# A change to a kernel

A Trainium2 kernel in raw Bass. Each change is traced through the code before it is run; then its result is given, and at the end why.

## The inputs

From the reference program:

~~~python
D_MODEL = 1024
BATCH = 1
SEQ = 512
DEPTH = 1
GRID_W = 64
HEAD_DIM = 64
N_HEADS_DIL = 8
N_HEADS_NA = 8
WIDTH_DIL = N_HEADS_DIL * HEAD_DIM
WIDTH_NA = N_HEADS_NA * HEAD_DIM
DIL_PATTERNS = ((128, 1), (512, 4), (2048, 16))
QUERY_BLOCK = 64
NA_ROWS_MAX = 8
NA_COLS = 16
T5_BUCKETS = 32
T5_MAX_DISTANCE = 1024
D_FF = 2816
CONV_WIDTH = 3
RMS_EPS = 1e-6
IN_SPLITS = (WIDTH_DIL, WIDTH_DIL, WIDTH_DIL, WIDTH_NA, WIDTH_NA, WIDTH_NA, D_MODEL, D_MODEL)
IN_COLS = sum(IN_SPLITS)
DEPTH_2 = 2
CTX_LEN = 256
N_BRANCH = 3
BRANCH_W = 1024
Q_BLOCK = 128
EPS = 1e-6
ROPE_BASE = 10000.0
NEG_INF = -1e30
MLA_HEADS = 8
MLA_NOPE = 64
MLA_ROPE = 32
MLA_V = 128
MLA_Q_RANK = 384
MLA_KV_RANK = 256
DIFF_HEADS = 8
DIFF_HD = 64
DIFF_V = 2 * DIFF_HD
SWA_HEADS = 16
SWA_KV_HEADS = 4
SWA_GROUP = SWA_HEADS // SWA_KV_HEADS
SWA_HD = 64
WINDOW = 128
D_IN = sum(IN_SPLITS_2)
_drawn_inputs = setup_inputs
def setup_inputs(seed=0):
    out = dict(first_inputs(seed))
    for name, value in second_inputs(seed + 1).items():
        if name != "x":
            out[name + "_2"] = value
    return out
def setup_inputs(seed=0):
    import zlib
    import numpy as np
    out = dict(_drawn_inputs(seed))
    spreads = {}
    factors = {'g_mix': 8.0,
     'g_ffn': 3.898,
     'conv_b': 8.0,
     'g_final': 2.714,
     'b_mod_2': 5.188,
     'norm_g_2': 5.635,
     'mla_q_norm_2': 8.0,
     'mla_kv_norm_2': 8.0,
     'diff_lq1_2': 2.911,
     'diff_lk1_2': 8.0,
     'diff_lk2_2': 6.283,
     'diff_subln_2': 8.0,
     'swa_sink_2': 8.0,
     'final_norm_2': 2.865}
    for name, (base, spread) in spreads.items():
        noise = np.random.default_rng([zlib.crc32(name.encode()), seed]).standard_normal(out[name].shape)
        drawn = base * np.exp(spread * noise) if base else spread * noise
        out[name] = __import__('jax').numpy.asarray(drawn.astype(out[name].dtype))
    for name, factor in factors.items():
        out[name] = (out[name] * factor).astype(out[name].dtype)
    return out
~~~

## The kernel

This version passes the check below. Parts that the changes do not touch are left out, as marked.

~~~python
import math
from contextlib import ExitStack
import numpy as np
import concourse.bass as bass
from concourse import mybir
F32 = mybir.dt.float32
F32R = mybir.dt.float32r
ACT = mybir.ActivationFunctionType
ALU = mybir.AluOpType
AXX = mybir.AxisListType.X
D = 1024
NK = D // 128
# ... lines 13 to 70 left out
class Stage:
    def __init__(self, kind, **kw):
        self.kind = kind
        self.p = kw
        self.base = {}
# ... lines 76 to 78 left out
        self.base = dict(base)
# ... lines 80 to 85 left out
def plan():
# ... lines 87 to 89 left out
    st += [Stage("merge", name="mix", subs=2, ctx=False), Stage("out", name="first", ctx=False)]
    st += [Stage("norm", what="h2", nk=8, size=D, ctx=False), Stage("up"), Stage("down")]
    st += [Stage("norm", what="gfinal", nk=8, size=D, ctx=False, rows=True)]
    for l in range(2):
# ... lines 94 to 99 left out
        st += [Stage("merge", name="merge", r=0, subs=1, ctx=cq, l=l)]
        st += [Stage("units", name="diff", n=8, nh=4, nn=0, subs=1, items=2 * ni, chunks=nc, unroll=1, **com)]
        st += [Stage("merge", name="merge", r=1, subs=1, ctx=cq, l=l)]
        st += [Stage("swapre", **com)]
        st += [Stage("units", name="swa", n=8, nh=2, nn=0, subs=1, items=2 * ni, chunks=nc, unroll=1, **com)]
        st += [Stage("merge", name="merge", r=2, subs=1, ctx=cq, l=l)]
# ... lines 106 to 111 left out
    keys = ("h n square added square_mm rstd scaled high low_row lat_sq lat_ss lat_rs lat_ri lat_sp lat_n rinv spread fin down_ev x_t mm_ev rope_in rope_mm roped q_mm k_mm k_out q_out kv_ev kv_low vt_in vt_mm v_ev z_ev tanh scores maxed exped normed "
# ... lines 113 to 116 left out
    for i, s in enumerate(st):
        s.base = dict(now)
        s.index = i
        k = s.kind
# ... lines 121 to 130 left out
        elif k == "units":
# ... lines 132 to 136 left out
            if s["name"] in ("dil", "na"):
                add(s, vt_in=n, vt_mm=n, v_ev=n, bias=n * (16 if s["name"] == "dil" else 64), mod_copy=n * s["nn"], mod_sum=n * s["nn"])
            if s["name"] == "mla":
                add(s, q_mm=n, q_out=n, kv_ev=n, kv_low=n, v_ev=n, z_ev=n, tanh=n, rope_mm=n, roped=n)
            if s["name"] == "diff":
                add(s, vt_in=n, vt_mm=n, v_ev=n, z_ev=n, tanh=n, rope_mm=2 * n, roped=2 * n, q_out=n, o_sq=n, o_ss=n, o_rs=n)
            if s["name"] == "swa":
                add(s, z_ev=n, tanh=n, rope_mm=n, roped=n)
        elif k == "merge":
            add(s, h=16 * s["subs"], tanh=8 * s["subs"], merged=8 * s["subs"], y_low=8, y_high=8, y_round=4)
# ... lines 147 to 175 left out
def program(nc, w, out, scratch_t5, scratch_na, rows_t5, rows_na):
    stages, totals = plan()
    ctx = ExitStack()
    with ctx:
# ... lines 180 to 182 left out
        HR = sb("h_high", [128, NK, TOK], F32R)
        HL = sb("h_low", [128, NK, TOK], F32R)
# ... lines 185 to 214 left out
        MOD = sb("mod", [128, 96, 2])
# ... lines 216 to 234 left out
        PS = ctx.enter_context(nc.psum_tensor("ps", [128, 4096], F32))
        def bank(b, n=512, lo=0):
# ... lines 237 to 257 left out
        S = {k: sem("s_" + k) for k in totals if k not in ("h", "n")}
# ... lines 259 to 261 left out
        s_low = sem("s_wlow")
# ... lines 263 to 294 left out
        def cnt(s, key, t, per, off):
            return t * per + (s.base[key] + off)
        def slot(s, ring, off):
            return (s.base[ring] + off) % 2
        def half(s, ring, t, per, off):
            assert per % 2 == 0 or isinstance(t, int)
            if isinstance(t, int):
                return (t * per + s.base[ring] + off) // 2
            return t * (per // 2) + (s.base[ring] + off) // 2
        def load_split(sp, s, t, per, off, parts):
            if not isinstance(t, int) or s.base["h"] + t * per + off >= 2:
                sp.wait_ge(s_low, cnt(s, "h", t, per, off - 1))
            k = slot(s, "h", off) if not isinstance(t, int) else (s.base["h"] + t * per + off) % 2
# ... lines 308 to 311 left out
        def load_plain(sp, s, t, per, off, parts):
            if not isinstance(t, int) or s.base["n"] + t * per + off >= 2:
                sp.wait_ge(s_n, cnt(s, "n", t, per, off - 1))
            k = slot(s, "n", off) if not isinstance(t, int) else (s.base["n"] + t * per + off) % 2
# ... lines 316 to 365 left out
        def sp_stage(sp, s):
            k, l = s.kind, s["l"]
# ... lines 368 to 408 left out
            elif k == "merge":
                if s["subs"] == 2:
                    def body(t, u, i):
                        for j in range(2):
                            if not (isinstance(i, int) and i + j == 0):
# ... lines 414 to 446 left out
        def raw_slot(s, t, per, off):
            return (s.base["h"] + t * per + off) % 2 if isinstance(t, int) else slot(s, "h", off)
        def act_high(act, s, t, per, off, nk=NK):
            k = raw_slot(s, t, per, off)
            g = s.base["h"] + off + (t * per if isinstance(t, int) else 2)
            if s["h_end"] is not None and isinstance(t, int) and g >= s["h_end"]:
# ... lines 453 to 457 left out
        def dve_low(dve, s, t, per, off, nk=NK):
            k = raw_slot(s, t, per, off)
            g = s.base["h"] + off + (t * per if isinstance(t, int) else 2)
            if s["h_end"] is not None and isinstance(t, int) and g >= s["h_end"]:
# ... lines 462 to 466 left out
        def split_steps(pe, s, t, per, off, m, groups, high=HR, low=HL, k0=0, nk=NK, ready=None, since=0):
            k = raw_slot(s, t, per, off)
            pe.wait_ge(s_low, cnt(s, "h", t, per, off + 1))
            last = None
            for lo, n, ps in groups:
                for kc in range(nk):
                    if ready is not None and lo == 0:
                        pe.wait_ge(S[ready], s.base[ready] - since + k0 + kc + 1)
                    trio = [(WR[:, k, kc, 0:m], high[:, k0 + kc, lo:lo + n]), (WR[:, k, kc, 0:m], low[:, k0 + kc, lo:lo + n]),
                            (WL[:, k, kc, 0:m], high[:, k0 + kc, lo:lo + n])]
                    for j, (a, b) in enumerate(trio):
                        last = mm(ps, a, b, start=kc == 0 and j == 0, stop=kc == nk - 1 and j == 2)
                    if kc < nk - 1 or lo != groups[-1][0]:
                        yield
            last.then_inc(s_h, 1)
            yield
        def pe_split(*a, **kw):
            for _ in split_steps(*a, **kw):
                pass
# ... lines 486 to 510 left out
        def few(steps, n):
            for _ in range(n):
# ... lines 513 to 521 left out
        def mod_block(pe, s, t, per, off, c, b, at=0):
# ... lines 523 to 525 left out
        def act_mod(act, s, t, per, off, b, at=0):
            act.wait_ge(s_n, cnt(s, "n", t, per, off + 1))
            act.activation(MP[:, :], bank(b, 128, at), ACT.Copy).then_inc(S["mod_copy"], 1)
        def plain_slot(s, t, per, off):
            return (s.base["n"] + t * per + off) % 2 if isinstance(t, int) else slot(s, "n", off)
# ... lines 531 to 534 left out
        def tgroups(b, ctxq, m=128):
            g = [(0, LAT, PS[0:m, 512 * b:512 * b + 512])]
            if ctxq:
                g.append((LAT, CTX, PS[0:m, 512 * b + 512:512 * b + 768]))
            return g
# ... lines 540 to 627 left out
        def done_by(s, n_side, group):
            groups = s["items"] // (2 if paired(s) else 1)
            if s["name"] == "mla":
                return min(max(n_side - TAIL, 0) * (group + 1) // (groups - 1), max(n_side - TAIL, 0))
            return max(n_side - TAIL, 0) * (group + 1) // groups
        def pe_scores(pe, s, t, u, i, sub, side, n_side):
            per, n = s["unroll"] * s["subs"], s["items"]
            size = 2 if paired(s) else 1
            pe.wait_ge(S["y"], cnt(s, "y", t, per, u * s["subs"] + sub))
            its = items_of(s, i, sub)
            for group in range(n // size):
                o = (u * s["subs"] + sub) * n + group * size
                if group * size >= 2:
                    freed = s["first"] or "mask" in its[group * size - 1]
                    key = "maxed" if freed else "exped"
                    pe.wait_ge(S[key], cnt(s, key, t, per * n, o - 2 + size))
                here = [(its[group * size + e], 2048 + 1024 * ((group * size + e) % 2)) for e in range(size)]
                mms = here[0][0]["mms"]
                for g, (lo, nn, k0) in enumerate(mms):
                    for e, (qx, kx) in enumerate(TERMS):
                        for it, b in here:
                            r = it["rows"]
                            last = mm(PS[:, b + lo:b + lo + nn], qx[r, it["q"]:it["q"] + 128], kx[r, k0:k0 + nn], start=e == 0,
                                      stop=e == 2, skip_group_check=True)
                            if e == 2 and g == len(mms) - 1:
                                last.then_inc(S["scores"], 1)
                few(side, done_by(s, n_side, group) - (done_by(s, n_side, group - 1) if group else 0))
            for _ in side:
                pass
        def act_exps(act, s, t, u, i, sub, splits, after=lambda idx: None):
# ... lines 658 to 672 left out
        def dve_softmax(dve, s, t, u, i, sub, splits, after=lambda idx: None):
# ... lines 674 to 762 left out
        def pe_values(pe, s, t, u, i, sub, beside=lambda: None, side=iter(()), first=0, n_side=1):
            n, per, cq = s["chunks"], s["unroll"] * s["subs"], s["cq"]
            chs = chunks_of(s, i, sub)
            po = u * s["subs"] + sub
            def turn(c):
                for j, tile in enumerate(chs[c][0]):
                    b = 2048 + 1024 * (c % 2) + 128 * j
                    last = nc.tensor.transpose(PS[:, b:b + 128], tile, ident[:, :])
                last.then_inc(S["transposed"], 1)
            def product(c):
                tiles, v, o, start, stop = chs[c]
                key = "pt_act" if c % 2 == 0 else "pt_dve"
                pe.wait_ge(S[key], cnt(s, key, t, per * n // 2, po * n // 2 + c // 2 + 1))
                last = mm(o, v, PT[:, c % 2, 0:128 * len(tiles)], start=start, stop=stop, skip_group_check=True)
                if c == n - 1 and not (cq and s["name"] in SCALED_LAST):
                    last.then_inc(S["o_done"], 1)
            if s["name"] in SCALED_LAST:
                pe.wait_ge(S["exped"], cnt(s, "exped", t, per * s["items"], (po + 1) * s["items"]))
            else:
                pe.wait_ge(S["normed"], cnt(s, "normed", t, per * s["items"], (po + 1) * s["items"]))
            if s["name"] != "swa":
                pe.wait_ge(S["v_ev"], cnt(s, "v_ev", t, s["unroll"], u + 1))
            turn(0)
            for c in range(1, n):
                turn(c)
                if c == 1:
                    beside()
                product(c - 1)
                if c - 1 >= first:
                    few(side, n_side)
            if s["name"] in SCALED_LAST:
                spread_inverses(pe, s, t, u)
            product(n - 1)
            if s["name"] in SCALED_LAST and cq:
                spread_context(pe, s)
# ... lines 798 to 800 left out
        def pe_twin_values(pe, s, t, u, i, beside=lambda: None, side=iter(()), free=lambda: None):
            n, per = s["chunks"], s["unroll"]
            chs = chunks_of(s, i, 0)
            def turn(c):
                if c == 1:
                    free()
                for j in range(2):
                    tiles = chs[c][j][0]
                    dst = turned(s, c, j, 128 * len(tiles))[0]
                    for e, tile in enumerate(tiles):
                        last = nc.tensor.transpose(dst[:, 128 * e:128 * e + 128], tile, ident[:, :])
                    last.then_inc(S["transposed"], 1)
            def product(c):
                pe.wait_ge(S["pt_act"], cnt(s, "pt_act", t, per * n, u * n + c + 1))
                pe.wait_ge(S["pt_dve"], cnt(s, "pt_dve", t, per * n, u * n + c + 1))
                for j in range(2):
                    tiles, v, o, start, stop = chs[c][j]
                    last = mm(o, v, turned(s, c, j, 128 * len(tiles))[1], start=start, stop=stop, skip_group_check=True)
                if c == n - 1 and not (s["cq"] and s["name"] in SCALED_LAST):
                    last.then_inc(S["o_done"], 1)
            if s["name"] in SCALED_LAST:
                pe.wait_ge(S["exped"], cnt(s, "exped", t, per * s["items"], (u + 1) * s["items"]))
            else:
                pe.wait_ge(S["normed"], cnt(s, "normed", t, per * s["items"], (u + 1) * s["items"]))
            if s["first"]:
                pe.wait_ge(S["v_ev"], cnt(s, "v_ev", t, s["unroll"], u + 1))
            turn(0)
            for c in range(1, n):
                turn(c)
                if c == 1:
                    beside()
                product(c - 1)
                next(side, None)
            if s["name"] in SCALED_LAST:
                spread_inverses(pe, s, t, u)
            product(n - 1)
            if s["name"] in SCALED_LAST and s["cq"]:
                spread_context(pe, s)
        def evac_twin(eng, s, t, u, i, j, after=lambda c: None):
# ... lines 840 to 849 left out
        def evac_pt(eng, s, t, u, i, sub, which, after=None):
# ... lines 851 to 868 left out
        def qk_steps(pe, s, t, u, i, ahead):
            name, cq, ui = s["name"], s["cq"], s["unroll"]
            if ahead and name != "swa":
                pe.wait_ge(S["v_ev"], cnt(s, "v_ev", t, ui, u))
            if name == "swa" and ahead:
                pe.wait_ge(S["roped"], cnt(s, "roped", t, ui, u))
            if name == "mla":
# ... lines 876 to 878 left out
                for lo, n, ps in tgroups(0, cq, 96):
                    for kc in range(3):
# ... lines 881 to 883 left out
                        yield
# ... lines 885 to 889 left out
                for lo, n, ps in tgroups(2, True, 64):
                    for kc in range(2):
                        last = mm(ps, WN[:, k, 288 + 192 * kc:288 + 192 * kc + 64], M[:, 3 + kc, lo:lo + n], start=kc == 0, stop=kc == 1)
                        if lo == 0 or kc == 0:
                            yield
                last.then_inc(S["kv_ev"], 1)
                yield
            elif name == "swa":
                yield from split_steps(pe, s, t, 2, 0, 128, tgroups(0, cq))
            else:
                if s["name"] == "dil" and not ahead:
                    pe_rows_two(pe, s, 3, (tgroups(0, False), tgroups(2, False)), "low_row")
                    return
                yield from split_steps(pe, s, t, s["nh"], 0, 128, tgroups(0, cq))
# ... lines 904 to 907 left out
                yield from split_steps(pe, s, t, s["nh"], 1, 128, tgroups(2, not s["first"]))
# ... lines 909 to 931 left out
        def v_steps(pe, s, t, u, i):
# ... lines 933 to 935 left out
            if s["first"]:
                pe.wait_ge(S["qk_low"], cnt(s, "qk_low", t, ui, u + 1))
                yield from split_steps(pe, s, t, 3, 2, 128, tgroups(0, False))
                return
            if name == "mla":
                pe.wait_ge(S["roped"], cnt(s, "roped", t, ui, u + 1))
                k = plain_slot(s, t, 2, u)
                for lo, n, ps in vgroups(0):
                    for kc in range(2):
                        last = mm(ps, M[:, 3 + kc, lo:lo + 128], WN[:, k, 288 + 192 * kc + 64:288 + 192 * kc + 192], start=kc == 0, stop=kc == 1)
                    if lo < 640:
                        yield
                last.then_inc(s_n, 1)
                yield
            else:
                pe.wait_ge(S["q_out"], cnt(s, "q_out", t, ui, u + 1))
                yield from split_steps(pe, s, t, 4, 2, 128, tgroups(0, True))
# ... lines 953 to 961 left out
        def pe_proj_z(pe, s, t, u, i):
# ... lines 963 to 965 left out
            if name == "mla":
                pe.wait_ge(S["roped"], cnt(s, "roped", t, ui, u + 1))
                pe_split(pe, s, t, 2, u, 128, tgroups(2, s["cq"]))
            elif name == "diff":
                pe_split(pe, s, t, 4, 3, 128, tgroups(2, s["cq"]))
# ... lines 971 to 1077 left out
        def dve_proj_v(dve, s, t, u, i, first=False):
# ... lines 1079 to 1088 left out
            nc.vector.tensor_copy(VB[:, 0:nt, 0:128], PS[:, 0:128 * nt].rearrange("p (a d) -> p a d", d=128)).then_inc(S["v_ev"], 1)
# ... lines 1090 to 1093 left out
        def act_proj_z(act, s, t, u, i):
# ... lines 1095 to 1104 left out
            last.then_inc(S["tanh"], 1)
        def dve_proj_z(dve, s, t, u, i):
# ... lines 1107 to 1111 left out
            dve.wait_ge(S["tanh"], cnt(s, "tanh", t, s["unroll"], u + 1))
# ... lines 1113 to 1116 left out
        def dve_output(dve, s, t, u, i, sub):
# ... lines 1118 to 1147 left out
            for lo, n, b in groups:
                src = EB[:, 0, lo:lo + n] if name == "diff" else PS[r, 512 * b:512 * b + n]
                dst = Y[r, bass.ds(i, 1), lo:lo + n].rearrange("p a t -> p (a t)") if not isinstance(i, int) else Y[r, i, lo:lo + n]
# ... lines 1151 to 1179 left out
        def moved(s):
            m = Stage(s.kind, **s.p)
            m.base = dict(s.base)
            for key, per in (("h", s["nh"]), ("n", s["nn"]), ("v_ev", 1), ("vt_in", 1), ("vt_mm", 1), ("z_ev", 1), ("q_out", 1), ("q_mm", 1), ("rope_in", 1), ("tanh", 1), ("kv_ev", 1), ("kv_low", 1),
# ... lines 1184 to 1193 left out
        def pe_units(pe, s):
            name = s["name"]
            nxt = moved(s)
            def prologue():
                for _ in qk_steps(pe, s, 0, 0, 0, False):
                    pass
                pe_rope(pe, s, 0, 0, name)
                for _ in v_steps(pe, s, 0, 0, 0):
                    pass
                if name == "diff":
                    pe_proj_z(pe, s, 0, 0, 0)
                pe_turn_v(pe, s, 0, 0)
            n_side = side_plan(s)[0]
            nz = 16 if s["cq"] else 8
            def swa_z(t, u, i):
                if i > 0:
                    pe.wait_ge(S["z_ev"], cnt(s, "z_ev", t, 1, u))
                yield from split_steps(pe, s, t, 2, 1, 128, tgroups(2, s["cq"]))
            def swa_side(t, u, i):
                yield from swa_z(t, u, i)
                yield from qk_steps(pe, nxt, t, u, i + 1, True)
            def qkv_steps(t, u, i):
                yield from qk_steps(pe, nxt, t, u, i + 1, True)
                yield from v_steps(pe, nxt, t, u, i + 1)
            def mla_z(t, u, i):
                pe.wait_ge(S["kv_low"], cnt(s, "kv_low", t, 2, u + 1))
                yield from split_steps(pe, s, t, 2, u, 128, tgroups(2, s["cq"]))
            def mla_side(t, u, i):
                yield from mla_z(t, u, i)
                yield from qk_steps(pe, nxt, t, u, i + 1, True)
            def z_taken(t, u):
                pe.wait_ge(S["z_ev"], cnt(s, "z_ev", t, 1, u + 1))
            def mod_col(k):
                i, e = k // s["nn"], k % s["nn"]
                return bank(1, 2, 2 * (4 * i + e + (0 if name == "dil" else 16)) if e < 4 else 64 + 2 * i)
            def mod_flush(k):
                mod_total(pe, s, 0, 0, k, mod_col(k))
            def late_mods(i, blocks):
                for e in blocks:
                    k = s["nn"] * i + e
                    if e >= s["nn"]:
                        continue
                    if k:
                        mod_flush(k - 1)
                    mod_block(pe, s, i, s["nn"], e, 0 if e < 4 else 1, 1, 384)
                    yield
                    yield
            def wait_q(t, u):
                pe.wait_ge(S["qk_low"], cnt(s, "qk_low", t, s["unroll"], u + 1))
            def step(t, u, i):
                wait_q(t, u)
                if name == "swa":
                    pe_scores(pe, s, t, u, i, 0, swa_side(t, u, i), nz + n_side)
                    pe_twin_values(pe, s, t, u, i, lambda: pe_rope(pe, nxt, t, u, name), free=lambda: z_taken(t, u))
                    return
                if name == "diff":
                    pe_scores(pe, s, t, u, i, 0, qkv_steps(t, u, i), n_side)
                    pe_values(pe, s, t, u, i, 0, lambda: pe_rope(pe, nxt, t, u, name))
                    pe_turn_v(pe, nxt, t, u)
                    pe_oss(pe, s, t, u, i)
                    pe_proj_z(pe, nxt, t, u, i + 1)
                    return
                if name == "mla":
                    pe_scores(pe, s, t, u, i, 0, mla_side(t, u, i), nz + n_side)
                    pe_values(pe, s, t, u, i, 0, lambda: pe_rope(pe, nxt, t, u, name))
                    for _ in v_steps(pe, nxt, t, u, i + 1):
                        pass
                    return
                pe_scores(pe, s, t, u, i, 0, qk_steps(pe, nxt, t, u, i + 1, True), n_side)
                values = v_steps(pe, nxt, t, u, i + 1)
                if s["first"]:
                    for _ in late_mods(i, (0,)):
                        pass
                    pe_twin_values(pe, s, t, u, i, side=late_mods(i, (1, 2)))
                else:
                    pe_values(pe, s, t, u, i, 0, lambda: pe_rope(pe, nxt, t, u, name), values, 3)
                for _ in values:
                    pass
                if s["first"]:
                    for _ in late_mods(i, (3,)):
                        pass
                pe_proj_z(pe, nxt, t, u, i + 1)
                pe_turn_v(pe, nxt, t, u)
                if s["first"]:
                    for _ in late_mods(i, (4,)):
# ... lines 1279 to 1290 stand in the diff
                    pe_twin_values(pe, s, t, u, i, side=late_mods(i, (1, 2)))
                    for _ in late_mods(i, (3, 4)):
# ... lines 1293 to 1303 stand in the diff
                    step(i, 0, i)
                epilogue(7, 0, 7)
            else:
                units(pe, s, prologue, step, epilogue)
        def load_bias(act, s, i):
            if s["name"] == "dil":
                src = bass.AP(tensor=scratch_t5.tensor, offset=scratch_t5.offset + 2 * i * 131072 + 128,
                              ap=[[1023, 128], [131072, 2], [1, 896]])
                act.dma_start(BT[:, :, :], src).then_inc(S["bias"], 16)
            else:
                for j in range(2):
                    for hf in range(2):
                        off = scratch_na.offset + (2 * i + j) * 64 * 1920 + (1 - hf) * 128 + 63
                        src = bass.AP(tensor=scratch_na.tensor, offset=off, ap=[[1919, 64], [128, 14], [1, 64]])
                        act.dma_start(BT[64 * hf:64 * hf + 64, j, :].rearrange("p (a c) -> p a c", c=64), src).then_inc(S["bias"], 16)
        def act_units(act, s):
            name = s["name"]
            nxt = moved(s)
            def mla_z(t, u, i, idx):
                if idx == z_group(s):
                    act_proj_z(act, s, t, u, i)
            def swa_z(t, u, i, idx):
                if idx == 2 * z_group(s) + 1:
                    act_proj_z(act, s, t, u, i)
                    act_high(act, nxt, t, 2, 1)
            def prologue():
                if s["first"]:
                    act.wait_ge(*((s_t5, 32) if s["name"] == "dil" else (s_na, 16)))
                    load_bias(act, s, 0)
                    if s["name"] == "dil":
                        act.wait_ge(s_rpb, 32)
                        act.dma_start(scratch_na, rows_na.rearrange("(h a) j -> h (a j)", h=8).unsqueeze(1).to_broadcast([8, 64, 1920])).then_inc(s_na, 16)
                act_proj_qk(act, s, 0, 0, 0, True)
                act_qk_high(act, s, 0, 0, 0)
                act_proj_v(act, s, 0, 0, 0, True)
                if name not in ("mla", "swa"):
                    act_proj_z(act, s, 0, 0, 0)
            def beside(i):
                def after(c):
                    if c in (1, 3):
                        act_mod(act, s, i, s["nn"], (c + 1) // 2, 1, 384)
                return after
            def step(t, u, i):
                def mid(idx):
                    if name == "swa":
                        swa_z(t, u, i, idx)
                    if name == "mla":
                        mla_z(t, u, i, idx)
                    if name == "diff" and idx == side_plan(s)[1] - 1:
                        act_q_out(act, nxt, t, u)
                act_exps(act, s, t, u, i, 0, splits(s, nxt, t, u, 0), mid)
                if s["first"]:
                    load_bias(act, s, i + 1)
                if name == "swa":
                    act_proj_qk(act, nxt, t, u, i + 1)
                    evac_twin(act, s, t, u, i, 0, lambda c: act_qk_high(act, nxt, t, u, i + 1) if c == 3 else None)
                    return
                act_proj_qk(act, nxt, t, u, i + 1)
                if s["first"]:
                    act_mod(act, s, i, s["nn"], 0, 1, 384)
                    evac_twin(act, s, t, u, i, 0, beside(i))
                else:
                    def between(c):
                        if c == 0 and name == "diff":
                            act_proj_v(act, nxt, t, u, i + 1)
                        if c == 2 and name == "diff":
                            act_high(act, nxt, t, 4, 3)
                        if c == 4:
                            act_qk_high(act, nxt, t, u, i + 1)
                    evac_pt(act, s, t, u, i, 0, 0, between)
                if name == "diff":
                    act_osq(act, s, t, u, i)
                else:
                    act_proj_v(act, nxt, t, u, i + 1)
                if s["first"]:
                    for e in range(3, s["nn"]):
                        act_mod(act, s, i, s["nn"], e, 1, 384)
                if name != "mla":
                    act_proj_z(act, nxt, t, u, i + 1)
            def epilogue(t, u, i):
                act_exps(act, s, t, u, i, 0, splits(s, nxt, t, u, 0) if name == "swa" else [])
# ... lines 1385 to 1540 left out
            for tt in range(tiles_of(s["ctx"])):
# ... lines 1542 to 1567 left out
            nt = tiles_of(s["ctx"])
# ... lines 1569 to 1592 left out
            nt = tiles_of(s["ctx"])
# ... lines 1594 to 1619 left out
        def latent_parts(s, g, kc):
            both = g == 1 or s["cq"]
            return [(0, LAT, bank(4 + 2 * g))] + ([(LAT, CTX, bank(5 + 2 * g, CTX))] if both else [])
        def latent_tiles(s, g):
            return tiles_of(g == 1 or s["cq"])
        LROWS = ((0, 1, 2), (3, 4))
        LSQ = PP[:, 0:5 * TOK].rearrange("p (a t) -> p a t", a=5)
        def pe_latent(pe, s, g):
            for kc in LROWS[g]:
                pe.wait_ge(S["lat_sq"], s.base["lat_sq"] + kc + 1)
                for tt in range(latent_tiles(s, g)):
                    last = mm(bank(5 + 2 * g, 2, 256 + 2 * tt), LSQ[:, kc, 128 * tt:128 * tt + 128], ones[:, 0:2], start=kc == LROWS[g][0] and tt == 0,
                              stop=kc == LROWS[g][-1], skip_group_check=True)
            last.then_inc(S["lat_ss"], 1)
        def pe_latent_spread(pe, s, g, base):
            pe.wait_ge(S["lat_ri"], base + g + 1)
            pe_spread(4 + 2 * g, LT2[:, g, :], g == 1 or s["cq"]).then_inc(S["lat_sp"], 1)
        def act_square(act, s, j):
            act.wait_ge(S["mm_ev"], s.base["mm_ev"] + 8 + j + 1)
            n = TOK if j >= 3 or s["cq"] else LAT
            act.activation(LSQ[:, j, 0:n], M[:, j, 0:n], ACT.Square).then_inc(S["lat_sq"], 1)
        def act_latent(act, s, g):
            act.wait_ge(S["lat_ss"], s.base["lat_ss"] + g + 1)
            nt = latent_tiles(s, g)
            sums = bank(5 + 2 * g, 2 * nt, 256).rearrange("p (a e) -> p a e", e=2)
            act.activation(LT2[:, g, 0:nt], sums[:, :, 0], ACT.Sqrt, scale=1.0 / (128 * len(LROWS[g])), bias=EPSB[:, :]).then_inc(S["lat_rs"], 1)
        def dve_latent_inverse(dve, s, g):
            nt = latent_tiles(s, g)
            dve.wait_ge(S["lat_rs"], s.base["lat_rs"] + g + 1)
            nc.vector.reciprocal(LT2[:, g, 0:nt], LT2[:, g, 0:nt]).then_inc(S["lat_ri"], 1)
        def dve_latent(dve, s, g):
            v = nc.vector
            dve.wait_ge(S["lat_sp"], s.base["lat_sp"] + g + 1)
            for kc in LROWS[g]:
                at = (V_QN + 3 * s["l"] + kc) if g == 0 else (V_KVN + 2 * s["l"] + kc - 3)
                for lo, n, ps in latent_parts(s, g, kc):
                    last = v.scalar_tensor_tensor(out=M[:, kc, lo:lo + n], in0=M[:, kc, lo:lo + n], scalar=VT[:, at:at + 1], in1=ps,
                                                  op0=ALU.mult, op1=ALU.mult)
            last.then_inc(S["lat_n"], 1)
            v.drain()
        def pe_stage(pe, s):
            k, l = s.kind, s["l"]
            if k == "setup":
                pe.wait_ge(s_vec, sum_vec)
                for j, n in ((0, 128), (1, 128), (2, 100)):
                    last = nc.tensor.transpose(PS[:, 128 * j:128 * j + n], VROW[0:n, j, :], ident[0:n, 0:n])
                last.then_inc(s_setup, 1)
                pe.wait_ge(s_load, sum_loads)
                pe.wait_ge(s_zero, 2)
                for hf in range(2):
                    last = mm(PS[0:8, 512 * (1 + hf):512 * (2 + hf)], REL[:, :], OH[0:33, 512 * hf:512 * hf + 512], start=True, stop=True)
                last.then_inc(s_t5v, 1)
                for kc in range(NK):
                    if kc >= 4:
                        pe.wait_ge(S["mm_ev"], kc - 3)
                    for a in range(4):
                        last = nc.tensor.transpose(bank(4 + kc % 4, 128, 128 * a), XROWS[a][:, 128 * kc:128 * kc + 128], ident[:, :])
                    last.then_inc(S["x_t"], 1)
            elif k == "mod":
                pe.wait_ge(s_cs, 2)
                def totals_of(g):
                    pe.wait_ge(S["mod_copy"], s.base["mod_copy"] + g + 1)
                    for e in range(4):
                        m = 4 * g + e
                        last = mm(PS[:, 2 * m:2 * m + 2], MPS[:, g % 2, 128 * e:128 * e + 128], PICK[:, :], start=True, stop=True)
                    last.then_inc(S["mod_sum"], 1)
                for g in range(4):
                    pe.wait_ge(s_wmod[g], 16)
                    mod_parts(bank(4 + g), lambda kc: WMOD[:, g, kc, :], 0).then_inc(s_mod, 1)
                    if g:
                        totals_of(g - 1)
                totals_of(3)
            elif k == "norm":
                pe_norm(pe, s)
            elif k == "units":
                pe_units(pe, s)
            elif k == "merge":
                subs = s["subs"]
                nk = 4 if subs == 2 else 8
                def body(t, u, i):
# ... lines 1700 to 1708 stand in the diff
                                 ready="y_high" if isinstance(i, int) and i == 0 else None)
                body(0, 0, 0)
                if subs == 1:
                    body(0, 1, 1)
                with pe.Fori(1, 8 // (2 // subs)) as t:
                    for u in range(2 // subs):
                        body(t, u, t * (2 // subs) + u)
            elif k == "out":
                if s["ctx"]:
                    pe_rows(pe, s)
                def body(t, u, i):
                    if s.base["out_ev"] + u - 1 > 0 or not isinstance(t, int):
                        pe.wait_ge(S["out_ev"], cnt(s, "out_ev", t, 2, u - 1))
                    pe_split(pe, s, t, 2, u, 128, tgroups(2 * u, s["ctx"]), ready="m_low" if isinstance(i, int) and i == 0 else None)
                for u in range(2):
                    body(0, u, u)
                with pe.Fori(1, 4) as t:
                    for u in range(2):
                        body(t, u, t * 2 + u)
            elif k == "up":
                def body(t, u, i):
                    for j in range(2):
                        if not (isinstance(i, int) and i < 2):
                            pe.wait_ge(S["up_ev"], cnt(s, "up_ev", t, 4, 2 * u + j - 3))
                        if isinstance(i, int) and i + j == 0:
                            pe_rows_two(pe, s, 4, (tgroups(0, False), tgroups(1, False)), "low_row")
                        elif not (isinstance(i, int) and i == 0):
                            pe_split(pe, s, t, 4, 2 * u + j, 128, tgroups(2 * u + j, False))
                        if not (isinstance(i, int) and i + j == 0):
                            mod_total(pe, s, t, 4, 2 * u + j - 1, PS[:, bass.ds(i * 4 + (7 * 512 + 2 * j - 2), 2)])
                        mod_block(pe, s, t, 4, 2 * u + j, 1, 6)
                body(0, 0, 0)
                body(0, 1, 1)
                with pe.Fori(1, NF // 2) as t:
                    for u in range(2):
                        body(t, u, t * 2 + u)
                mod_total(pe, s, 0, 0, 43, bank(7, 2, 86))
            elif k == "down":
                for b in range(22):
                    hf, kb = b % 2, b // 2
                    k = (s.base["h"] + b) % 2
                    if b == 0:
                        pe.wait_ge(S["up_ev"], s.base["up_ev"])
                    if b == 1:
                        pe.wait_ge(s_fence["act"], s.index)
                        pe.wait_ge(s_fence["dve"], s.index)
                    pe.wait_ge(S["f_low"], s.base["f_low"] + kb)
                    pe.wait_ge(s_low, s.base["h"] + b + 1)
                    for m in range(4):
                        for a in range(2):
                            fh, fl = f_rows(kb, a)
                            trio = [(WR[:, k, 4 * a + m], fh), (WR[:, k, 4 * a + m], fl), (WL[:, k, 4 * a + m], fh)]
                            for e, (x, y) in enumerate(trio):
                                last = mm(bank(4 * hf + m), x, y, start=kb == 0 and a == 0 and e == 0, stop=kb == 10 and a == 1 and e == 2,
                                          skip_group_check=True)
                    last.then_inc(s_h, 1)
            elif k == "pre":
                pe_rows_two(pe, s, 0, (tgroups(0, s["cq"]), tgroups(2, s["cq"])), "low_row")
                for j in range(2, 6):
                    pe.wait_ge(S["mm_ev"], s.base["mm_ev"] + 8 + j - 1)
                    m = 96 if j == 5 else 128
                    pe_split(pe, s, 0, 0, j, m, tgroups(2 * (j % 2), s["cq"] or j >= 3, m))
                    if j == 3:
                        pe_latent(pe, s, 0)
                    if j == 4:
                        pe_latent_spread(pe, s, 0, s.base["lat_ri"])
                pe.wait_ge(S["mm_ev"], s.base["mm_ev"] + 8 + 6)
                mm(bank(2)[0:96, :], TAB["rot_mla"][:, :], Q[0:96, 0:LAT], start=True, stop=True).then_inc(S["rope_mm"], 1)
                pe_latent(pe, s, 1)
            elif k == "swapre":
                for j in range(4):
                    if j >= 2:
                        pe.wait_ge(S["mm_ev"], s.base["mm_ev"] + 8 + j - 1)
                        pe.wait_ge(S["k_out"], s.base["k_out"] + j - 1)
                    pe_split(pe, s, 0, 0, j, 128, tgroups(2 * (j % 2), True))
                for g in range(4):
                    if g == 0:
                        pe.wait_ge(S["mm_ev"], s.base["mm_ev"] + 8 + 4)
                    mm(bank(4 + g), TAB["rot_hd"][:, :], KB[:, g, 0:LAT], start=True, stop=True).then_inc(S["rope_mm"], 1)
                for e in range(2):
# ... lines 1789 to 1800 left out
        def act_stage(act, s):
            k, l = s.kind, s["l"]
# ... lines 1803 to 1822 left out
            elif k == "merge":
# ... lines 1824 to 1829 left out
                def body(t, u, i):
                    for j in range(subs):
                        off = u * subs + j
                        opens = isinstance(i, int) and i + j == 0
# ... lines 1834 to 1843 left out
                        if s.base["merged"] + off >= 2 or not isinstance(t, int):
# ... lines 1845 to 1847 left out
                        last.then_inc(S["tanh"], 1)
# ... lines 1849 to 1855 left out
            elif k == "out":
# ... lines 1857 to 1860 left out
                def body(t, u, i):
                    act_high(act, s, t, 2, u + 1)
                    if isinstance(i, int) and i == 0:
                        return
                    act.wait_ge(S["out_ev"], cnt(s, "out_ev", t, 2, u))
                    if not isinstance(t, int) or t == 3:
                        act.wait_ge(S["added"], cnt(s, "added", t, 2, u - 3))
                    for big, lo, n in [(XT, 0, LAT)] + ([(CT, LAT, CTX)] if s["ctx"] else []):
                        src = big[:, i - 1, :] if isinstance(i, int) else big[:, bass.ds(i - 1, 1), :].rearrange("p a t -> p (a t)")
                        dst = squares(0, lo, n) if isinstance(i, int) and i == 1 else SQ[:, 1 - u, lo:lo + n]
# ... lines 1871 to 1932 left out
        def dve_stage(dve, s):
            k, l = s.kind, s["l"]
# ... lines 1935 to 1983 left out
            elif k == "merge":
# ... lines 1985 to 1995 left out
                def body(t, u, i):
                    for j in range(subs):
                        off = u * subs + j
                        first = isinstance(i, int) and i + j == 0
# ... lines 2000 to 2005 left out
                        dve.wait_ge(S["tanh"], cnt(s, "tanh", t, 2, off + 1))
# ... lines 2007 to 2012 left out
                        dst = M[:, i, 0:nn] if isinstance(i, int) else M[:, bass.ds(i, 1), 0:nn].rearrange("p a t -> p (a t)")
# ... lines 2014 to 2025 left out
            elif k == "out":
# ... lines 2027 to 2034 left out
                def body(t, u, i):
                    dve_low(dve, s, t, 2, u + 1)
                    dve.wait_ge(s_h, cnt(s, "h", t, 2, u + 1))
                    for lo, n, ps in tgroups(2 * u, s["ctx"]):
# ... lines 2039 to 2041 left out
                        gate = MOD[:, bass.ds(i + g0, 1), c]
                        last = v.scalar_tensor_tensor(out=dst, in0=ps, scalar=gate, in1=dst, op0=ALU.mult, op1=ALU.add)
# ... lines 2044 to 2048 left out
            elif k == "up":
# ... lines 2050 to 2054 left out
                def body(t, u, i):
                    for j in range(2):
# ... lines 2057 to 2068 left out
                        if j == 0 and not (isinstance(i, int) and i == 0):
# ... lines 2070 to 2169 left out
        def fence(eng, me, s):
            eng.drain().then_inc(s_fence[me], 1)
            if me == "pe" and (s.kind in ("pre", "units") or s.kind == "norm" and s["what"] in ("h1", "h2", "layer")):
                return
            if me == "act" and (s.kind == "down" or s["what"] == "gfinal"):
                return
            if me == "pe" and (s["what"] == "gfinal" or s.kind == "up"):
                return
            for other in s_fence:
                if other != me:
                    eng.wait_ge(s_fence[other], s.index + 1)
        block = ctx.enter_context(nc.Block())
        @block.sync
        def _(sp):
            for s in stages:
# ... lines 2185 to 2195 left out
        def _(pe):
            for s in stages:
# ... lines 2198 to 2200 left out
        def _(act):
            for s in stages:
# ... lines 2203 to 2205 left out
        def _(dve):
            for s in stages:
# ... lines 2208 to 2212 left out
def kernel(**inputs):
    import numpy as _np
    import concourse.bacc as _bacc
    from concourse import mybir as _mybir
    from concourse.bass_utils import run_bass_kernel_spmd as _run
# ... lines 2218 to 2223 left out
    for key, a in arrays.items():
        w[key[3:]] = nc.dram_tensor(key, a.shape, _mybir.dt.from_np(a.dtype), kind="ExternalInput").ap()
    out = nc.dram_tensor("out", (1, LAT, D), _mybir.dt.float32, kind="ExternalOutput").ap()
# ... lines 2227 to 2233 left out
~~~

## The check

Each version is built for the chip and then run in the instruction-level simulator with its race detector on. The run must end, and the outputs must be finite and agree with the reference within bounds. A version can fail by a data race, a semaphore race, a deadlock, NaN or inf, wrong values, a read of memory that it has not written, or a refusal by the build. The simulator fills memory that was never written with NaN and refuses most reads of bytes that still belong to an earlier tile.

## Change 1, to the kernel above

~~~diff
--- before.py
+++ after.py
@@ -1279,12 +1279,14 @@
                         pass
             def epilogue(t, u, i):
                 wait_q(t, u)
+                merge = stages[s.index + 1]
+                gate = split_steps(pe, merge, 0, 4, 0, 128, tgroups(0, merge["ctx"])) if merge.kind == "merge" else iter(())
                 if name == "swa":
                     pe_scores(pe, s, t, u, i, 0, swa_z(t, u, i), nz)
                 elif name == "mla":
                     pe_scores(pe, s, t, u, i, 0, mla_z(t, u, i), nz)
                 else:
-                    pe_scores(pe, s, t, u, i, 0, iter(()), 0)
+                    pe_scores(pe, s, t, u, i, 0, gate, 16 if merge["ctx"] else 8)
                 if s["first"]:
                     for _ in late_mods(i, (0,)):
                         pass
@@ -1293,11 +1295,13 @@
                         pass
                     mod_flush(s["nn"] * s["n"] - 1)
                 elif name == "swa":
-                    pe_twin_values(pe, s, t, u, i, free=lambda: z_taken(t, u))
+                    pe_twin_values(pe, s, t, u, i, side=gate, free=lambda: z_taken(t, u))
                 else:
-                    pe_values(pe, s, t, u, i, 0)
+                    pe_values(pe, s, t, u, i, 0, side=gate, n_side=3)
                 if name == "diff":
                     pe_oss(pe, s, t, u, i)
+                for _ in gate:
+                    pass
             if name == "swa":
                 prologue()
                 for i in range(7):
@@ -1700,9 +1704,9 @@
                     for j in range(subs):
                         off = u * subs + j
                         gb = j if subs == 2 else 0
-                        if s.base["tanh"] + off > 0 or not isinstance(t, int):
+                        if not (isinstance(i, int) and i + j == 0):
                             pe.wait_ge(S["tanh"], cnt(s, "tanh", t, 2, off if subs == 2 else u))
-                        pe_split(pe, s, t, 4, 2 * off, 128, tgroups(gb, s["ctx"]))
+                            pe_split(pe, s, t, 4, 2 * off, 128, tgroups(gb, s["ctx"]))
                         if s.base["merged"] + off > 0:
                             pe.wait_ge(S["merged"], cnt(s, "merged", t, 2, off))
                         pe_split(pe, s, t, 4, 2 * off + 1, 128, tgroups(2 + gb, s["ctx"]), high=YH, low=YL, k0=4 * gb, nk=nk,
~~~

### Trace

1. The hunks in order.
 - Epilogue: `gate` is `split_steps` for the following merge, h block 0, into `tgroups(0, merge["ctx"])`, which is bank 0 and also bank 1 columns 0..255 with context. It touches s_low, s_h, WR, WL, HR and HL. If the next stage is not a merge, it is empty.
 - `pe_scores` in the dil, na and diff epilogues takes `gate` as its side work, with 8 or 16 as the side count.
 - `pe_twin_values` (swa) and `pe_values` (mla, diff) take `gate` as their side work. A drain loop follows.
 - Merge PE body: for i + j == 0 the tanh wait and the block 0 `pe_split` go away. Other trips keep both.

2. Is block 0 issued exactly once? In the merge, `body(0, 0, 0)` with j = 0 skips it. For mix (subs = 2), j = 1 has off = 1 and still issues block 2 into `tgroups(1)`. In the Fori, i is not an int, so the new condition is true. The gate uses t = 0, per 4, off 0, so it waits for s_low at base h + 1 and increments s_h once. `few` and `for _ in gate` share one generator, so a drained gate yields nothing more. `last.then_inc(s_h, 1)` runs once per merge, provided a units stage precedes it. The printed order has merge after diff and after swa. The plan lines before mix and before the mla merge are left out.

3. Does the s_h order still match the ring? In swa, `swa_z` (block 1 of head 7) is the side of `pe_scores`, and `for _ in side: pass` empties it before the values start the gate. In mla the same holds for `mla_z`. In diff, z of head 7 was issued by `pe_proj_z(pe, nxt, ...)` in step 6. For dil and na, `v_steps` for head 7 was drained in step 6. Every earlier h block therefore precedes merge block 0 on the tensor queue, whose matmuls complete in program order, as the Trainium skill's TensorE page states. The count stays monotone.

4. Can the s_low wait deadlock? The increment comes from `dve_low`, and DVE cannot enter the merge until PE has fenced. The low half of block 0 must therefore be made inside the units stage. In "out", `dve_low(dve, s, t, 2, u + 1)` handles the next block, so its block 0 is made by the preceding stage. swa shows `act_high(act, nxt, t, 2, 1)`, also ahead of its use. The mix load skips i + j == 0 in SP. These agree with production across stages.
 In diff, the gate waits during the scores of head 7, when the z weights of that head are already consumed. In mla, the gate starts after `product(0)`, with z already consumed. The DVE and ACT epilogue order that makes the block is left out. No printed line puts it behind a later PE event.

5. Does an old reader of bank 0 remain in swa? The head 7 query was projected into `tgroups(0, cq)`. Its raw values must be roped before reuse: `qk_steps` waits on "roped". In the epilogue, `wait_q` waits on qk_low of head 7, which belongs to the finished low split of q. The gate comes after that, in the values. The z banks are 2 and 3. This closes by `wait_q(t, u)`.

6. mla: V of head 7 was written to `vgroups(0)` after the values of head 6 and copied into VB. `pe_values` waits on `v_ev` before `turn(0)`, and the first gate step follows `product(0)`. This closes by `pe.wait_ge(S["v_ev"], ...)`.

7. diff and na: `pe_turn_v(pe, nxt, t, u)` fills columns from 0 upward, and DVE copies `PS[:, 0:128 * nt]` into VB with `v_ev`. The gate runs inside `pe_scores`, before the `v_ev` wait in the values. `qk_steps` has an explicit `v_ev` wait in the same position and the gate has none. Is there another order?
 - For group * size >= 2, PE waits on maxed or exped. In a first stage, maxed for head 7 comes from the softmax of that head, which follows the step 6 V copy in stage order. In diff, exped needs that maximum. VectorE is a strict FIFO by the Trainium skill, and the semaphore fires on completion.
 - Group 0 has no such wait. Its gate share is `max(n_side - TAIL, 0) // groups`; TAIL and the item count of na are left out. With n_side = 8 it is zero or very small.
 - The first gate matmul also waits for s_low of merge block 0, a DVE increment. In diff this block follows z, so its low part would stand in or after the z work, later than the V copy. In na its place relative to the copy is left out.
 The suspicion stays possible only for the first group of na. No printed line establishes it.

8. Does anything overwrite bank 0 or 1 after the gate? na `late_mods` use bank 1 only, at column 384 for blocks and low columns for totals, while the mix gate has ctx False and uses bank 0. Scores and transposes from `pe_values` sit at 2048 and above, banks 4 to 7. The old merge issued block 0 straight after the epilogue, because the PE fence after units returns without waiting. Values and inverse spreads still being read were therefore not ordered before those writes by the fence. The positions of `o`, `spread_inverses` and `pe_oss` are left out. For swa, `z_taken` at c == 1 frees banks 2 and 3 just before the transposes of `turn(1)`.

9. PSUM accumulation: gate matmuls interleave with products and scores. Each gate group starts with `start=kc == 0 and j == 0`, which clears bits in its own bank only. With context, bank 0 is finished before bank 1 starts, since `groups` is the outer loop. A score group in banks 4 to 7 is untouched.

10. The removed tanh wait: at i + j == 0 it asked only for base tanh, meaning all earlier tanh reads. Those read z from banks 2 and 3, or the earlier merge's gate banks, which have been reused since. After mla and diff, bank 2 is next written by block 1, whose first matmul waits `ready="y_high"`, made in the merge by a side that passed the fence; in swa the transposes of `turn(1)` write it first, behind `z_taken`. This closes by those waits.

11. Operands: HR and HL are the same tensors that the merge used, and no printed units line writes them. ACT in the merge reads bank 0 after its fence against PE, and the matmuls are earlier still. No new shape or engine is involved.

12. Weighing: the riskiest access is the gate's first write to bank 0 beside the VB copy in na. It is mostly closed by the maxed wait and by s_low, with group 0 resting on lines left out. Second is an s_low produced too late in the mla epilogue. Neither is shown to fail, and block count, ring order and PSUM groups all agree. The forecast is a pass with moderate confidence, a data race being the main alternative.

Verdict before the run: it passes the check (chance of passing: 60 in 100).

### Result

The version failed with a data race.

~~~text
PsumBankConflict: PSUM bank conflict (core 0): PE WRITE(ps) and the earlier DVE READ(ps) both use PSUM bank 0, partitions 0-31, and nothing orders them: the earlier instruction is DVE instruction #431 and engine PE is only synchronized with DVE instructions through #430.
Prior Instruction I-18481 : DVE TensorCopy wait:S[s_vt_mm]>=8 out=[dt.float32@v_set:[[1536, 128], [256, 4], [1, 128]]] in=[dt.float32@ps_set:[[4096, 128], [1, 512]]]  update:S[s_v_ev]++1
Current Instruction I-3166 :  PE Matmult wait:S[s_wlow]>=25 out=[dt.float32@ps_set:[[4096, 128], [1, 512]]] in=[dt.float32r@h_high_set:[[6144, 128], [1, 512]], dt.float32r@w_high_set:[[2048, 128], [1, 128]]] start_tensor_calc=True stop_tensor_calc=False tile_size=(128, 128) tile_position=(0, 0) 
~~~

## Trying a fix

Step 7 found this fault. The message gives the last na unit: PE I-3166 waits only for s_wlow >= 25, while DVE #431, whose completion raises v_ev, reads bank 0. The gate needs the v_ev wait of `qk_steps`, at its first step; swa has no such count.

~~~diff
--- before.py
+++ after.py
@@ -1281,5 +1281,9 @@
                 wait_q(t, u)
                 merge = stages[s.index + 1]
-                gate = split_steps(pe, merge, 0, 4, 0, 128, tgroups(0, merge["ctx"])) if merge.kind == "merge" else iter(())
+                def gate_steps():
+                    if name != "swa":
+                        pe.wait_ge(S["v_ev"], cnt(s, "v_ev", t, s["unroll"], u + 1))
+                    yield from split_steps(pe, merge, 0, 4, 0, 128, tgroups(0, merge["ctx"]))
+                gate = gate_steps() if merge.kind == "merge" else iter(())
                 if name == "swa":
                     pe_scores(pe, s, t, u, i, 0, swa_z(t, u, i), nz)
~~~

The wait counts the last unit's V copy, so PE cannot write bank 0 or 1 before DVE has read them, in na and diff alike. PE is already synchronized through DVE #430, so the na copy has nothing unfinished before it and no cycle is expected there. For mla the wait repeats one in `pe_values`. What remains is a hidden conflict over bank 0 or 1, or a late s_low, in a later stage whose lines are left out. A pass is more likely. Chance of passing: 70 in 100.

The patched version passed the check.

The run confirms that the added `v_ev` wait orders the V copy before the gate; no chip ran the patched version. It cures the fault and keeps block 0 early. The gate can start no sooner than that copy. For mla the wait adds nothing, and for diff no run tested it alone. The try states "the last na unit" as given by the message. The message prints counts, and they fit that unit, but the unit count itself rests on left-out lines.

## Why change 1 failed

The rule comes from the skill's PSUM page: TensorE must not write a bank and quadrant while VectorE reads it, so something has to order the two. Before the change, block 0 came in the merge, after `pe_twin_values` had waited on `v_ev` under `if s["first"]`.

A chip can be harmed too. The PSUM page says a TensorE write at the same time as a VectorE read of one bank and quadrant raises `PSUM_COLLISION` with wrong data, and the gate could also overwrite V before it is copied.

The trace in hindsight. Step 7 found the place and then discounted it. It noted that `qk_steps` has the wait and the gate has none, and that group 0 has no `maxed` wait. It then treated a share that "is zero or very small" as nearly safe. One matmul is enough.

It leaned on s_low as well, arguing for diff that the low half comes after the V copy. A count of low weight blocks covers the copy only if the increment that meets it follows the copy on DVE. For this gate the message shows that 25 can be reached before the copy, so step 12 was wrong to count s_low as closing na. Step 12 did rank this access as the riskiest, but called it "mostly closed". With no printed line ordering the write after the copy it was open, and that should have lowered the forecast of a pass.

Steps 3 and 7 also speak of head 7 for na, and step 3 for dil too. The message's counts fit four units in each, so the last index is likely 3.

Step 7 left diff resting on the same argument. The patched version's wait covers diff as well; whether diff alone would have raced was not run.

To carry over. When matmuls are moved forward into another stage's side work, find the wait for the last reader of their PSUM bank before the first one. A semaphore that only says the weights are ready does not stand for that reader, even if the same engine increments both, unless the increment waited for is shown to come after the reader on that engine.
